# A change to a kernel

A Trainium2 kernel in raw Bass. Each change is traced through the code before it is run; then its result is given, and at the end why.

## The inputs

From the reference program:

~~~python
D_MODEL = 2048
BATCH = 1
SEQ = 256
DEPTH = 2
HEAD_DIM = 128
FOX_HEADS = 8
DSA_HEADS = 8
IDX_HEADS = 16
IDX_DIM = 64
IDX_TOPK_MAX = 256
SWA_HEADS = 32
SWA_KV_HEADS = 4
SWA_HEAD_DIM = 64
SWA_WINDOW = 128
Q_BLOCK = 128
DSA_Q_BLOCK = 64
ROPE_THETA = 10000.0
EPS = 1e-6
NEG = -1e30
FOX_W = FOX_HEADS * HEAD_DIM
DSA_W = DSA_HEADS * HEAD_DIM
SWA_W = SWA_HEADS * SWA_HEAD_DIM
SWA_KV_W = SWA_KV_HEADS * SWA_HEAD_DIM
EVEN_SPLITS = [FOX_W, FOX_W, FOX_W, FOX_W, FOX_HEADS,
               DSA_W, DSA_W, DSA_W, DSA_W,
               IDX_HEADS * IDX_DIM, IDX_DIM, IDX_HEADS]
EVEN_IN = sum(EVEN_SPLITS)
ODD_SPLITS = [SWA_W, SWA_KV_W, SWA_KV_W, SWA_W]
ODD_IN = sum(ODD_SPLITS)
N_EVEN = (DEPTH + 1) // 2
N_ODD = DEPTH // 2
kernel_name = "hybrid_fox_dsa_swa_gated"
_drawn_inputs = setup_inputs
def setup_inputs(seed: int = 0) -> dict:
    key = jax.random.key(seed)
    ks = jax.random.split(key, 13)
    nrm = lambda k, shape, s: jax.random.normal(k, shape, jnp.float32) * s
    gain = lambda k, shape: 1.0 + 0.02 * jax.random.normal(k, shape, jnp.float32)
    return {
        "x": nrm(ks[0], (BATCH, SEQ, D_MODEL), 1.0),
        "norm_even": gain(ks[1], (N_EVEN, D_MODEL)),
        "w_in_even": nrm(ks[2], (N_EVEN, D_MODEL, EVEN_IN), D_MODEL ** -0.5),
        "b_f_even": nrm(ks[3], (N_EVEN, FOX_HEADS), 0.1),
        "g_qk_fox": gain(ks[4], (N_EVEN, 2, HEAD_DIM)),
        "g_qk_dsa": gain(ks[5], (N_EVEN, 2, HEAD_DIM)),
        "g_kidx": gain(ks[6], (N_EVEN, IDX_DIM)),
        "w_out_even": nrm(ks[7], (N_EVEN, FOX_W + DSA_W, D_MODEL), (FOX_W + DSA_W) ** -0.5),
        "norm_odd": gain(ks[8], (N_ODD, D_MODEL)),
        "w_in_odd": nrm(ks[9], (N_ODD, D_MODEL, ODD_IN), D_MODEL ** -0.5),
        "g_qk_swa": gain(ks[10], (N_ODD, 2, SWA_HEAD_DIM)),
        "sinks": nrm(ks[11], (N_ODD, SWA_HEADS), 0.5),
        "w_out_odd": nrm(ks[12], (N_ODD, SWA_W, D_MODEL), SWA_W ** -0.5),
    }
def setup_inputs(seed=0):
    import zlib
    import numpy as np
    out = dict(_drawn_inputs(seed))
    spreads = {}
    factors = {'norm_even': 3.835,
     'b_f_even': 4.288,
     'g_qk_fox': 8.0,
     'g_qk_dsa': 8.0,
     'g_kidx': 6.165,
     'norm_odd': 8.0,
     'g_qk_swa': 8.0,
     'sinks': 33.726}
    for name, (base, spread) in spreads.items():
        noise = np.random.default_rng([zlib.crc32(name.encode()), seed]).standard_normal(out[name].shape)
        drawn = base * np.exp(spread * noise) if base else spread * noise
        out[name] = __import__('jax').numpy.asarray(drawn.astype(out[name].dtype))
    for name, factor in factors.items():
        out[name] = (out[name] * factor).astype(out[name].dtype)
    return out
~~~

## The kernel

This version passes the check below. Parts that the changes do not touch are left out, as marked.

~~~python
from contextlib import ExitStack
import concourse.bass as bass
from concourse import mybir
F32 = mybir.dt.float32
F32R = mybir.dt.float32r
ALU = mybir.AluOpType
ACT = mybir.ActivationFunctionType
AX = mybir.AxisListType
P = 128
T = 2
CW = 512
VK = 2
RAW = 4
HL = 4
LEAD = HL - 1
EPS = 1e-6
MASKED = 1e30
TAKEN = -3e38
BESIDE = (([1, 4, 7, 10], [3, 6, 9, 12], [4, 7, 10, 13], [5, 8, 11, 14]),
          ([0, 3, 6, 9], [2, 5, 8, 11], [3, 6, 9, 12], [5, 7, 10, 13]))
AT_END = (([0, 2, 4, 6], [2, 4, 6, 8], [3, 5, 7, 9], [4, 6, 8, 10]),
          ([-1, 2, 5, 8], [1, 4, 7, 10], [2, 5, 8, 11], [4, 7, 10, 12]))
class Steps:
    def __init__(self, eng, sem):
        self.eng, self.sem, self.n, self.base = eng, sem, 0, 0
    def did(self, instruction):
        instruction.then_inc(self.sem, 1)
        self.n += 1
    def settle(self):
        self.eng.wait_ge(self.sem, self.base + self.n)
    def enter(self, turn, per_turn):
        self.base, self.start, self.per = turn * per_turn, self.n, per_turn
    def leave(self, turns):
        assert self.n - self.start == self.per, (self.sem, self.n - self.start)
        self.n, self.base = self.start + self.per * turns, 0
def hybrid_trunk(nc, x, norm_even, w_in_even, b_f_even, g_qk_fox, g_qk_dsa, g_kidx, w_out_even,
                 norm_odd, w_in_odd, g_qk_swa, sinks, w_out_odd, rope, out):
    D = x.shape[2]
    KT = D // P
    OC = D // CW
    V = KT // VK
    EVEN = w_in_even.shape[2]
    H0, HD = 8, 128
    IH, ID = 16, 64
    SH, SKV, SD = 32, 4, 64
    TOPK = x.shape[1] // 4
# ... lines 47 to 49 left out
    IQ = DSA + 4 * FW
    IW = (EVEN - IQ) // 3
    IXW = IH * ID + ID + IH + H0
# ... lines 53 to 59 left out
    NCH = OUT1 + OC
# ... lines 61 to 63 left out
    with ctx:
        def sb(name, shape, dt=F32):
            return ctx.enter_context(nc.sbuf_tensor(name, shape, dt))
        def sem(name):
            return ctx.enter_context(nc.semaphore(name))
# ... lines 69 to 72 left out
        resid = sb("resid", [P, T, D])
        ixT = sb("ixT", [P, 8, T * P])
        bias = sb("bias", [P, 12, 3 * P])
# ... lines 76 to 78 left out
        qk = sb("qk", [P, T, CW])
        sq = sb("sq", [P, T, CW])
        tmp = sb("tmp", [P, T, CW])
        vals = sb("vals", [P, T, CW])
        gate = sb("gate", [P, T, CW])
        qT, kT = sb("qT", [P, 4, T * P]), sb("kT", [P, 4, T * P])
        prob = sb("prob", [P, 2, 2, 3 * P])
        ysb = sb("ysb", [P, 2, T, P])
        kT_now, v_now = sb("kT_now", [P, T * P]), sb("v_now", [P, T, SD])
# ... lines 88 to 95 stand in the diff
        one_c = cols(1)
        ssq = cols(8).rearrange("p (t c) -> p t c", t=T)
        ssum = cols(T)
        var, lnv, r0, na, nb, rinv = (cols(16) for _ in range(6))
        rstd, nrstd = cols(T), cols(T)
        negmax = cols(8).rearrange("p (b a t) -> p b a t", b=2, a=2)
        rowmax = cols(8).rearrange("p (b a t) -> p b a t", b=2, a=2)
        rowsum = cols(8).rearrange("p (b a t) -> p b a t", b=2, a=2)
        esink = cols(8).rearrange("p (b a t) -> p b a t", b=2, a=2)
        sinkdiff = cols(8).rearrange("p (b a t) -> p b a t", b=2, a=2)
        rsum = cols(4).rearrange("p (a t) -> p a t", a=2)
        sink_now = cols(8)
        sinks_b = cols(SH)
# ... lines 109 to 115 stand in the diff
        norm_rows = qT[0:2 * KT, 0, 0:P]
        rope_sb = kT[:, :, :].rearrange("p h n -> p (h n)")[:, 0:T * (HD + SD)].rearrange("p (t n) -> p t n", t=T)
        probT = ixT[:, :, :].rearrange("p h n -> p (h n)")[:, 0:2 * 3 * P].rearrange("p (a n) -> p a n", a=2)
        ix = resid[:, :, :].rearrange("p t d -> p (t d)")[:, 0:T * IXW].rearrange("p (t n) -> p t n", t=T)
        score = resid[:, :, :].rearrange("p t d -> p (t d)")[:, T * IXW:T * IXW + 3 * P]
        ikn = resid[:, :, :].rearrange("p t d -> p (t d)")[:, T * IXW + 3 * P:T * IXW + 3 * P + 512].rearrange(
            "p (t a d) -> p t a d", t=T, a=4)
        ikT = kT_now
        gains = qk[:, :, :].rearrange("p t n -> p (t n)")
        lf_b = [vals[:, :, :].rearrange("p t (h n) -> p t h n", h=4), gate[:, :, :].rearrange("p t (h n) -> p t h n", h=4)]
        ps_proj = [ctx.enter_context(nc.psum_tensor(f"ps_proj{i}", [P, CW], F32)) for i in range(4)]
        ps_s = ctx.enter_context(nc.psum_tensor("ps_s", [P, CW], F32))
# ... lines 128 to 134 stand in the diff
        out_stored = sem("out_stored")
        hi_ready, lo_ready, visit_done = sem("hi_ready"), sem("lo_ready"), sem("visit_done")
        chunk_read = sem("chunk_read")
        out_added = sem("out_added")
        consts_ready = sem("consts_ready")
        tables_ready = sem("tables_ready")
        norms_flipped, norms_ready = sem("norms_flipped"), sem("norms_ready")
        x_flipped, xhi_ready, xlo_ready = sem("x_flipped"), sem("xhi_ready"), sem("xlo_ready")
        squares_ready = sem("squares_ready")
        var_ready, root_ready = sem("var_ready"), sem("root_ready")
        rstd_ready = sem("rstd_ready")
        qk_read, qk_normed, qk_swapped, qk_ready = sem("qk_read"), sem("qk_normed"), sem("qk_swapped"), sem("qk_ready")
        qk_flipped, qkT_ready = sem("qk_flipped"), sem("qkT_ready")
        vals_ready, sig_ready, gate_ready = sem("vals_ready"), sem("sig_ready"), sem("gate_ready")
        scores_done, max_ready, prob_ready = sem("scores_done"), sem("max_ready"), sem("prob_ready")
        prob_flipped, probT_ready = sem("prob_flipped"), sem("probT_ready")
        pv_done, y_ready, y_flipped, yhi_ready, ylo_ready = (
            sem("pv_done"), sem("y_ready"), sem("y_flipped"), sem("yhi_ready"), sem("ylo_ready"))
        kv_picked, sinks_picked = sem("kv_picked"), sem("sinks_picked")
        ix_swapped, ix_roped, ix_flipped, ixT_ready = sem("ix_swapped"), sem("ix_roped"), sem("ix_flipped"), sem("ixT_ready")
        ik_swapped, ik_read = sem("ik_swapped"), sem("ik_read")
        logits_done, relu_ready, weighed = sem("logits_done"), sem("relu_ready"), sem("weighed")
        gate_abs, gate_soft, logf_ready, lfb_ready = sem("gate_abs"), sem("gate_soft"), sem("logf_ready"), sem("lfb_ready")
        cq_done, cq_ready, ck_done, ck_read = sem("cq_done"), sem("cq_ready"), sem("ck_done"), sem("ck_read")
        dve_did, act_did, pool_did = sem("dve_did"), sem("act_did"), sem("pool_did")
# ... lines 160 to 163 left out
        x_dram = x[0].rearrange("(t p) d -> p t d", p=P)
        out_dram = out[0].rearrange("(t p) d -> p t d", p=P)
        rope_dram = rope.rearrange("(t p) d -> p t d", p=P)
# ... lines 167 to 169 left out
        def landed_count(c, s):
            turns = 2 * c + s // RAW
            if isinstance(c, int) and c < GROUP0:
                return 16 * (turns + 1) + (16 * (turns - 3) if c == 2 else 0)
            return 16 * (turns + 1) + 32
        def event_of(kind, k=0):
            return {"rstd0": 0, "ik": 1, "even": 2 + k, "rstd1": 10, "kv": 11, "odd": 12 + k}[kind]
        block = ctx.enter_context(nc.Block())
# ... lines 178 to 184 stand in the diff
                                    src[:, k:k + VK, bass.ds(first_col, width)]).then_inc(w_landed[s % RAW], 16)
            def ring_free(c, s):
                if not isinstance(c, int) or V * c + s >= RAW:
                    sp.wait_ge(lo_ready, V * c + s - RAW + 1)
# ... lines 189 to 203 left out
            sp.wait_ge(weighed, 9 + 9)
            for c in range(OC):
                sp.dma_start(resid[:, :, c * CW:(c + 1) * CW], x_dram[:, :, c * CW:(c + 1) * CW]).then_inc(resid_landed, 16)
# ... lines 207 to 209 left out
            for s in range(V):
                ring_free(KV, s)
                weights(KV, s, w1, SH * SD)
            with sp.Fori(0, 4) as group:
                for part in range(2):
                    for s in range(V):
                        c = group * 2 + part + SWA0
                        ring_free(c, s)
                        weights(c, s, w1, group * CW + part * (SH * SD + 2 * SKV * SD))
# ... lines 219 to 235 stand in the diff
                        h, l = w_hi[:, s % HL, k, 0:width], w_lo[:, s % HL, k, 0:width]
# ... lines 237 to 242 stand in the diff
                    pe.wait_ge(*free)
                if isinstance(c, int) and c in (0, KV):
                    pe.wait_ge(xlo_ready, (V if c else 0) + s + 1)
# ... lines 246 to 263 stand in the diff
                    pe.wait_ge(qkT_ready, step)
                for b in range(2):
                    for t in range(T):
                        a = b * 2 * P + t * P
                        mm = nc.tensor.transpose(ps_t[:, a:a + P], qk[:, t, (2 * half + b) * P:(2 * half + b + 1) * P],
                                                 ident[:, :])
                mm.then_inc(qk_flipped, 1)
# ... lines 271 to 276 left out
            def scores_odd(n, j, group):
# ... lines 278 to 280 left out
                for a, bank in enumerate((ps_s, ps_t)):
                    r = slice(a * SD, (a + 1) * SD)
                    nc.tensor.matmul(bank[:, 0:P], qT[r, j, 0:P], kT_now[r, 0:P], start=True, stop=True)
                    mm = nc.tensor.matmul(bank[:, P:3 * P], qT[r, j, P:2 * P], kT_now[r, :], start=True, stop=True)
                mm.then_inc(scores_done, 1)
            def flip_prob(n, j, odd):
                pe.wait_ge(prob_ready, n + 1)
                for a in range(2 if odd else 1):
                    bank = (ps_p, ps_s)[a]
                    for b in range(3):
                        mm = nc.tensor.transpose(bank[:, b * P:(b + 1) * P], prob[:, j % 2, a, b * P:(b + 1) * P],
                                                 ident[:, :])
                mm.then_inc(prob_flipped, 1)
# ... lines 294 to 304 left out
            def pv_odd(n, j, group):
# ... lines 306 to 308 left out
                for a in range(2):
# ... lines 310 to 312 left out
                    mm = nc.tensor.matmul(o[1], probT[:, a, 2 * P:3 * P], v_now[:, 1, :], start=False, stop=True)
                mm.then_inc(pv_done, 1)
            def flip_y(n, j):
                pe.wait_ge(y_ready, n + 1)
                for t in range(T):
                    mm = nc.tensor.transpose(ps_o[:, 2 * P + t * P:2 * P + (t + 1) * P], ysb[:, j % 2, t, :], ident[:, :])
                mm.then_inc(y_flipped, 1)
            def attention(h, base, group, odd, stages=BESIDE):
                at = stages[odd]
                for j in range(4):
                    if h == at[3][j]:
                        flip_y(base + j, j)
                for j in range(4):
                    if h == at[2][j]:
                        (pv_odd if odd else pv_even)(base + j, j, group)
                for j in range(4):
                    if h == at[1][j]:
                        flip_prob(base + j, j, odd)
                for j in range(4):
                    if h == at[0][j]:
                        (scores_odd if odd else scores_even)(base + j, j, group)
            def output_stage(layer):
                c0 = OUT1 if layer else OUT0
                base = 16 * layer + 12
                for v, (c, s) in enumerate(OUT_ORDER):
# ... lines 338 to 341 left out
                    if s == 0 and c >= 2:
                        pe.wait_ge(out_added, OC * layer + c - 1)
                    if v == 0:
                        attention(-1, base, 3, layer == 1, AT_END)
                        pe.wait_ge(ylo_ready, base)
                    if s == 6 and c < 2:
                        pe.wait_ge(ylo_ready, base + 2)
                    if s == 7 and c < 2:
                        pe.wait_ge(ylo_ready, base + 4)
                    if layer == 0 and v == 20:
                        flip_x(1, 0)
                    if layer == 0 and v == 23:
                        flip_x(1, 1)
                    if layer == 0 and v == 29:
                        flip_x(1, 2)
                    project(c0 + v // V, v % V, (c0 + c) % 2, y_hi, y_lo, kt=VK * s, first=s == 0, last=s == 7)
# ... lines 358 to 366 stand in the diff
                        flip_x(0, (s + 1) // 2)
                    free = (None, (norms_ready, 1), (chunk_read, 1))[c]
                    chunk_visit(c, s, c % 2, free, chunk_width(c))
            pe.wait_ge(consts_ready, 2)
            for part in range(4):
                for s in range(V):
# ... lines 373 to 380 left out
                    if 5 <= h < 9:
# ... lines 382 to 386 left out
                        for b in range(2):
                            for t in range(T):
                                a = b * 2 * P + t * P
                                mm = nc.tensor.transpose(bank[:, a:a + P], ix[:, t, (2 * i + b) * P:(2 * i + b + 1) * P],
                                                         ident[:, :])
                        mm.then_inc(ix_flipped, 1)
                    if h == 9:
                        pe.wait_ge(ixT_ready, 2)
                        for t in range(T):
                            mm = nc.tensor.transpose(ps_t[:, t * P:(t + 1) * P],
                                                     ikn[:, t, 2:4, :].rearrange("p a d -> p (a d)"), ident[:, :])
                        mm.then_inc(ix_flipped, 1)
                    if 10 <= h < 14:
# ... lines 400 to 404 left out
                        for b in range(2):
# ... lines 406 to 409 left out
                            mm = nc.tensor.matmul(o[:, P:2 * P], lf[:, 1, hh % 4, :], tri[:, 0:P], start=False, stop=True)
                        mm.then_inc(ck_done, 1)
                    if 11 <= h < 19:
# ... lines 413 to 416 left out
                        for a, bank in enumerate((ps_s, ps_p)):
                            r = slice(a * ID, (a + 1) * ID)
                            nc.tensor.matmul(bank[:, 0:P], ixT[r, i, 0:P], ikT[r, 0:P], start=True, stop=True)
                            mm = nc.tensor.matmul(bank[:, P:3 * P], ixT[r, i, P:2 * P], ikT[r, :], start=True, stop=True)
                        mm.then_inc(logits_done, 1)
# ... lines 422 to 462 left out
        def _(act):
            own = Steps(act, act_did)
            def split_hi(c, s, width=CW):
                act.wait_ge(w_landed[s % RAW], landed_count(c, s))
                if not isinstance(c, int) or V * c + s >= HL:
                    act.wait_ge(visit_done, V * c + s - HL + 1)
                nc.scalar.activation(w_hi[:, s % HL, :, 0:width], w_raw[:, s % RAW, :, 0:width], ACT.Copy)\
                    .then_inc(hi_ready, 1)
            def ahead(c, s, next_width=CW):
                if s < V - LEAD:
                    split_hi(c, s + LEAD, chunk_width(c))
                else:
# ... lines 475 to 491 stand in the diff
                    i = nc.scalar.activation(tmp[:, t, :], resid[:, t, c * CW:(c + 1) * CW], ACT.Square,
                                             accum_out=ssq[:, t, c:c + 1])
                i.then_inc(squares_ready, 1)
            def root(e, n):
                act.wait_ge(var_ready, e + 1)
                own.did(nc.scalar.activation(lnv[:, 0:n], var[:, 0:n], ACT.Ln))
                own.settle()
                nc.scalar.activation(r0[:, 0:n], lnv[:, 0:n], ACT.Exp, scale=-0.5).then_inc(root_ready, 1)
            def read_index(c):
                act.wait_ge(visit_done, V * (c + 1))
# ... lines 502 to 508 left out
            def read_qk(c, bank, width, k, settled):
                act.wait_ge(visit_done, (c + 1) * V)
# ... lines 511 to 523 left out
            def read_vals(c, bank, at=0, width=CW):
                act.wait_ge(visit_done, (c + 1) * V)
# ... lines 526 to 529 left out
            def read_gate(c, bank):
                act.wait_ge(visit_done, (c + 1) * V)
# ... lines 532 to 542 left out
            def exp_scores(n, j, odd):
                act.wait_ge(max_ready, n + 1)
                for a in range(2 if odd else 1):
                    for t in range(T):
                        r = (slice(0, P), slice(P, 3 * P))[t]
                        i = nc.scalar.activation(prob[:, j % 2, a, r], prob[:, j % 2, a, r], ACT.Exp,
                                                 bias=negmax[:, j % 2, a, t:t + 1], accum_out=rowsum[:, j % 2, a, t:t + 1])
# ... lines 550 to 560 left out
            def attention(h, base, kt, odd, stages=BESIDE):
                at = stages[odd]
                for j in range(4):
                    if h == at[3][j]:
                        y_hi_part(base + j, kt + j)
                for j in range(4):
                    if h == at[1][j]:
                        move_probT(base + j, j, odd)
                for j in range(4):
                    if h == at[0][j] + 1:
                        exp_scores(base + j, j, odd)
            def output_stage(layer):
                c0 = OUT1 if layer else OUT0
                for v in range(len(OUT_ORDER)):
# ... lines 575 to 581 left out
                        act.wait_ge(sinks_picked, 4)
                    if v < 14:
                        attention(v, 16 * layer + 12, 12, layer == 1, AT_END)
                    if layer == 0:
# ... lines 586 to 616 stand in the diff
                        read_index(c - 1)
            for part in range(4):
                for s in range(V):
                    h = V * part + s
                    ahead(GROUP0 + part, s)
                    if h == 0:
# ... lines 623 to 627 left out
                        nc.scalar.activation(lzf, ezf, ACT.Ln, bias=one_c).then_inc(gate_soft, 1)
# ... lines 629 to 639 left out
                    if 11 <= h < 19:
                        i = h - 11
                        act.wait_ge(logits_done, i + 1)
                        if i >= 2:
                            act.wait_ge(weighed, i - 1)
# ... lines 645 to 682 left out
                            read_vals(c0 + 2, (GROUP0 + 2) % 2)
                own.leave(3)
            output_stage(0)
            for s in range(V):
# ... lines 687 to 692 stand in the diff
                    h = V * part + s
                    ahead(SWA0 + part, s)
                    if h == 0:
                        act.wait_ge(rstd_ready, 2)
                        read_qk(KV, KV % 2, SKV * SD, 8, 4)
                        read_vals(KV, KV % 2, SKV * SD, SKV * SD)
# ... lines 699 to 731 left out
        def _(dve):
            own = Steps(dve, dve_did)
            v_ = nc.vector
            def split_lo(c, s, width=CW):
                dve.wait_ge(hi_ready, V * c + s + 1)
                v_.tensor_tensor(w_lo[:, s % HL, :, 0:width], w_raw[:, s % RAW, :, 0:width],
                                 w_hi[:, s % HL, :, 0:width], ALU.subtract).then_inc(lo_ready, 1)
# ... lines 739 to 754 left out
            def variance(ss, n, count):
                own.settle()
                v_.tensor_scalar(var[:, 0:n], ss, 1.0 / count, EPS, ALU.mult, ALU.add).then_inc(var_ready, 1)
# ... lines 758 to 768 left out
            def stream_rstd(layer):
                dve.wait_ge(squares_ready, OC * (layer + 1))
# ... lines 771 to 773 left out
                v_.tensor_scalar(nrstd, rstd, -1.0, None, ALU.mult).then_inc(rstd_ready, 1)
# ... lines 775 to 782 left out
            def qk_norm(e, nh, dh):
# ... lines 784 to 786 left out
                v_.tensor_tensor(h, h, rinv[:, 0:n].unsqueeze(2).to_broadcast([P, n, dh]), ALU.mult).then_inc(qk_normed, 1)
# ... lines 788 to 791 left out
            def qk_rope(k, nh, dh, twice=False):
                dve.wait_ge(qk_swapped, k + 1)
                own.settle()
                if twice:
                    to = qk[:, :, :].rearrange("p t (h a d) -> p t h a d", a=2, d=dh)
# ... lines 797 to 799 left out
                else:
                    v_.tensor_tensor(heads(qk, nh, dh), heads(tmp, nh, dh), heads(sq, nh, dh), ALU.add).then_inc(qk_ready, 1)
# ... lines 802 to 808 left out
            def shift_scores_even(n, j, slot):
                dve.wait_ge(scores_done, n + 1)
                own.did(v_.tensor_tensor(prob[:, j % 2, 0, :], ps_s[:, 0:3 * P], bias[:, slot, :], ALU.subtract))
                own.settle()
                v_.tensor_reduce(negmax[:, j % 2, 0, 0:1], prob[:, j % 2, 0, 0:P], AX.X, ALU.max, negate=True)
                v_.tensor_reduce(negmax[:, j % 2, 0, 1:2], prob[:, j % 2, 0, P:3 * P], AX.X, ALU.max, negate=True)\
                    .then_inc(max_ready, 1)
            def shift_scores_odd(n, j):
# ... lines 817 to 828 left out
                v_.tensor_scalar(negmax[:, j % 2, :, :], rowmax[:, j % 2, :, :], -1.0, None, ALU.mult).then_inc(max_ready, 1)
# ... lines 830 to 849 left out
            def attention(h, base, slot, kt, odd, stages=BESIDE):
                at = stages[odd]
                for j in range(4):
                    if h == at[3][j]:
                        y_lo_part(base + j, kt + j)
                for j in range(4):
                    if h == at[2][j]:
                        make_y(base + j, j, odd)
                for j in range(4):
                    if h == at[0][j]:
# ... lines 860 to 866 stand in the diff
            def add_output(layer, c, done):
                dve.wait_ge(visit_done, done)
# ... lines 869 to 874 stand in the diff
            def output_stage(layer):
# ... lines 876 to 882 stand in the diff
                            add_output(layer, c, V * c0 + at)
                    if not (layer and v >= len(OUT_ORDER) - LEAD):
                        ahead(c0 + v // V, v % V)
# ... lines 886 to 898 stand in the diff
                    ahead(c, s, chunk_width(c + 1))
                    if c == 0 and s in (0, 2, 4):
                        x_lo_part(0, s // 2 + 1)
                    if c == 0 and s == 4:
# ... lines 903 to 908 stand in the diff
                    ahead(GROUP0 + part, s)
                    if h == 0:
                        dve.wait_ge(chunk_read, 3)
                        dve.wait_ge(consts_ready, 2)
                        dve.wait_ge(tables_ready, 1)
                        dve.wait_ge(small_landed, N_SMALL)
                        own.did(v_.tensor_tensor(ikn[:, :, 0, :], ik, ik, ALU.mult))
# ... lines 916 to 930 left out
                        v_.tensor_tensor(ikn[:, :, 2, :], ikn[:, :, 1, :], tab64_c[:, 1, :, :], ALU.mult).then_inc(ik_read, 1)
# ... lines 932 to 955 left out
                    if h == 4:
                        dve.wait_ge(cq_done, 1)
                        v_.tensor_copy(cq, ps_o[:, 0:2 * H0].rearrange("p (t h) -> p t h", t=T)).then_inc(cq_ready, 1)
# ... lines 959 to 980 left out
                    if 11 <= h < 19:
                        i0 = h - 11
                        dve.wait_ge(relu_ready, i0 + 1)
                        for a in range(2):
                            hh = 2 * i0 + a
                            own.settle()
                            if a == 0 and i0:
                                dve.wait_ge(weighed, i0)
# ... lines 989 to 997 left out
                        i.then_inc(weighed, 1)
# ... lines 999 to 1002 left out
                    if h == 2 * V + 4:
                        qk_cos(1, 4, HD, tab_c[:, 1])
                    if h == 2 * V + 5:
                        qk_rope(1, 4, HD)
                    if h == 19:
                        dve.wait_ge(weighed, 8)
                        own.did(v_.tensor_tensor(score[:, 0:P], score[:, 0:P], mask[:, 0:P], ALU.subtract))
# ... lines 1010 to 1034 stand in the diff
                own.enter(turn, 20)
                c0 = turn * 4 + GROUP0 + 4
                kind = (turn + 1) >> 1
                for part in range(4):
                    for s in range(V):
                        h = V * part + s
# ... lines 1041 to 1047 stand in the diff
                            if h == (1 + b) * V + 2 + b:
                                qk_norm(turn * 2 + event_of("even", 2 + b), 4, HD)
                            if h == (1 + b) * V + 4:
                                qk_cos(turn * 2 + 2 + b, 4, HD, tab_c[:, kind * 2 + b])
                            if h == (1 + b) * V + 6:
                                qk_rope(turn * 2 + 2 + b, 4, HD)
# ... lines 1054 to 1082 left out
            with dve.Fori(0, 3) as turn:
                own.enter(turn, 38)
                c0 = turn * 2 + SWA0 + 2
                for part in range(2):
                    for s in range(V):
                        h = V * part + s
                        ahead(c0 + part, s)
                        if h == 0:
# ... lines 1091 to 1097 stand in the diff
                            qk_norm(turn + event_of("odd", 1), 8, SD)
                        if h == V + 3:
                            qk_cos(turn + 10, 8, SD, tab64_c[:, 2])
                        if h == V + 5:
                            qk_rope(turn + 10, 8, SD)
# ... lines 1103 to 1106 left out
        def _(pool):
# ... lines 1108 to 1111 left out
            g.affine_select(out=ident[:, :], in_=ident[:, :], pattern=[[-1, P]], compare_op=ALU.is_equal, fill=0.0,
                            base=0, channel_multiplier=1).then_inc(consts_ready, 1)
            own.did(g.memset(tri, 1.0))
            own.did(g.memset(mask[:, :], 0.0))
            own.settle()
            g.memset(one_c, 1.0)
            own.did(g.affine_select(out=tri[:, 0:P], in_=tri[:, 0:P], pattern=[[1, P]], compare_op=ALU.is_ge, fill=0.0,
                                    base=0, channel_multiplier=-1))
            for b in (0, 2):
                own.did(g.affine_select(out=mask[:, b * P:(b + 1) * P], in_=mask[:, b * P:(b + 1) * P], pattern=[[-1, P]],
# ... lines 1122 to 1127 stand in the diff
                own.did(g.tensor_scalar(gains[:, at:at + w], gains[:, at:at + w], w ** -0.5, None, ALU.mult))
            own.settle()
            def table(tc, ts, at, dh, rope_at, roped=True, gained=True, signal=None):
                half = dh // 2
                if not roped:
                    own.did(g.tensor_copy(tc, gains[:, at:at + dh].unsqueeze(1).to_broadcast([P, T, dh])))
# ... lines 1134 to 1176 left out
            def swap(k, nh, dh, table):
                pool.wait_ge(qk_normed, k + 1)
                h = dh // 2
                src = qk[:, :, :].rearrange("p t n -> p (t n)")[:, 0:T * nh * dh].rearrange("p (t h d) -> p t h d", t=T, d=dh)
# ... lines 1181 to 1183 left out
                g.tensor_tensor(dst[:, :, :, h:dh], src[:, :, :, 0:h],
                                table[:, :, h:dh].unsqueeze(2).to_broadcast([P, T, nh, h]), ALU.mult).then_inc(qk_swapped, 1)
# ... lines 1186 to 1193 left out
            def pick(group):
# ... lines 1195 to 1200 left out
                g.tensor_copy(v_now[:, :, :], vals[:, :, bass.ds(group * SD, SD)]).then_inc(kv_picked, 1)
# ... lines 1202 to 1234 left out
~~~

## The check

Each version is built for the chip and then run in the instruction-level simulator with its race detector on. The run must end, and the outputs must be finite and agree with the reference within bounds. A version can fail by a data race, a semaphore race, a deadlock, NaN or inf, wrong values, a read of memory that it has not written, or a refusal by the build. The simulator fills memory that was never written with NaN and refuses most reads of bytes that still belong to an earlier tile. The race detector takes semaphore waits and drains, with what follows from them, as order. Queue order serves between TensorE's matmuls and transposes, except in the row-tile case below; on another engine it does not order a compute instruction's write after an earlier compute instruction's read, whatever the distance. It also counts as data races, when nothing orders them, two engines on one PSUM bank and 32-partition quadrant, reads included; two matmuls from different row tiles of one tiling mode into one bank and quadrant; and two Pool instructions in which different Q7 cores both read or both write the same 16 partitions, the cores being counted from each operand's start partition. A wait on an engine's compute instruction covers its earlier compute instructions. Most reads of SBUF or PSUM bytes last written under another tensor's name are refused, padding included.

## Change 1, to the kernel above

~~~diff
--- before.py
+++ after.py
@@ -88,8 +88,8 @@
         ident = sb("ident", [P, P])
         mask = sb("mask", [P, 3 * P])
         norms = sb("norms", [P, 2 * KT])
-        small = sb("small", [P, 360])
-        col = iter(range(0, 360))
+        small = sb("small", [P, 384])
+        col = iter(range(0, 384))
         def cols(n):
             a = [next(col) for _ in range(n)][0]
             return small[:, a:a + n]
@@ -109,7 +109,7 @@
         bf_b = cols(H0)
         zf, nzf, azf, mzf, ezf, lzf, logf = (cols(T * H0).rearrange("p (t h) -> p t h", t=T) for _ in range(7))
         cq = cols(T * H0).rearrange("p (t h) -> p t h", t=T)
-        top8 = cols(8)
+        top8 = cols(T * 8).rearrange("p (t n) -> p t n", t=T)
         ssumq = cols(16)
         spare = cols(1)
         tri = ysb[:, :, :, :].rearrange("p b t n -> p (b t n)")[:, 0:2 * P]
@@ -128,7 +128,7 @@
         ps_t = ctx.enter_context(nc.psum_tensor("ps_t", [P, CW], F32))
         ps_p = ctx.enter_context(nc.psum_tensor("ps_p", [P, CW], F32))
         ps_o = ctx.enter_context(nc.psum_tensor("ps_o", [P, CW], F32))
-        x_landed = [sem(f"x_landed{c}") for c in range(4)]
+        x_landed = [sem(f"x_landed{i}") for i in range(KT // 2)]
         small_landed, norms_landed = sem("small_landed"), sem("norms_landed")
         resid_landed = sem("resid_landed")
         w_landed = [sem(f"w_landed{i}") for i in range(RAW)]
@@ -178,7 +178,9 @@
         @block.sync
         def _(sp):
             def load_x(c):
-                sp.dma_start(resid[:, :, c * CW:(c + 1) * CW], x_dram[:, :, c * CW:(c + 1) * CW]).then_inc(x_landed[c], 16)
+                for i in (2 * c, 2 * c + 1):
+                    r = slice(i * 2 * P, (i + 1) * 2 * P)
+                    sp.dma_start(resid[:, :, r], x_dram[:, :, r]).then_inc(x_landed[i], 16)
             def weights(c, s, src, first_col, width=CW, at=0, k_tile=None):
                 k = VK * s if k_tile is None else k_tile
                 return sp.dma_start(w_raw[:, s % RAW, :, at:at + width],
@@ -219,17 +221,21 @@
             for v, (c, s) in enumerate(OUT_ORDER):
                 ring_free(OUT1 + v // V, v % V)
                 weights(OUT1, v % V, wo1, c * CW, k_tile=VK * s)
-            for c in range(OC):
+            for c in range(OC - 1):
                 sp.wait_ge(out_added, OC + c + 1)
                 sp.dma_start(out_dram[:, :, c * CW:(c + 1) * CW], resid[:, :, c * CW:(c + 1) * CW]).then_inc(out_stored, 16)
-            sp.wait_ge(out_stored, 16 * OC)
+            for t in range(T):
+                sp.wait_ge(out_added, 2 * OC + t)
+                sp.dma_start(out_dram[:, t, (OC - 1) * CW:], resid[:, t, (OC - 1) * CW:]).then_inc(out_stored, 16)
+            sp.wait_ge(out_stored, 16 * (OC + 1))
         @block.tensor
         def _(pe):
             def project(c, s, bank, acts_hi, acts_lo, kt=None, width=CW, first=False, last=False):
                 k0 = VK * s if kt is None else kt
                 pe.wait_ge(lo_ready, V * c + s + 1)
-                for k in range(VK):
-                    for t in range(T):
+                ending = V * c + s == V * NCH - 1 if isinstance(c, int) else False
+                for k, t in ([(k, t) for t in range(T) for k in range(VK)] if ending else
+                             [(k, t) for k in range(VK) for t in range(T)]):
                         o = ps_proj[2 * bank + t][:, 0:width]
                         a_hi = acts_hi[:, k0 + k, t * P:(t + 1) * P]
                         a_lo = acts_lo[:, k0 + k, t * P:(t + 1) * P]
@@ -237,6 +243,8 @@
                         nc.tensor.matmul(o, a_hi, h, start=first and k == 0, stop=False)
                         nc.tensor.matmul(o, a_hi, l, start=False, stop=False)
                         mm = nc.tensor.matmul(o, a_lo, h, start=False, stop=last and k == VK - 1)
+                        if ending and (k, t) == (VK - 1, 0):
+                            mm.then_inc(visit_done, 1)
                 mm.then_inc(visit_done, 1)
             def chunk_visit(c, s, bank, free=None, width=CW):
                 if s == 0 and free is not None:
@@ -246,18 +254,19 @@
                 project(c, s, bank, x_hi, x_lo, width=width, first=s == 0, last=s == V - 1)
             def flip_x(layer, c):
                 banks = (ps_s, ps_t) if c % 2 == 0 else (ps_p, ps_o)
-                if layer == 0:
-                    pe.wait_ge(x_landed[c], 16)
-                else:
+                if layer:
                     pe.wait_ge(out_added, c + 1)
                 if c >= 2:
                     pe.wait_ge(xlo_ready, V * layer + 2 * (c - 1))
                 for k in range(4):
+                    if layer == 0 and k % 2 == 0:
+                        pe.wait_ge(x_landed[2 * c + k // 2], 16)
                     for t in range(T):
                         a = (k % 2) * 2 * P + t * P
                         mm = nc.tensor.transpose(banks[k // 2][:, a:a + P],
                                                  resid[:, t, c * CW + k * P:c * CW + (k + 1) * P], ident[:, :])
-                mm.then_inc(x_flipped, 1)
+                    if k % 2:
+                        mm.then_inc(x_flipped, 1)
             def flip_qk(step, half):
                 pe.wait_ge(qk_ready, step // 2 + 1)
                 if not isinstance(step, int) or step >= 1:
@@ -358,9 +367,9 @@
                     if v < 14:
                         attention(v, base, 3, layer == 1, AT_END)
             pe.wait_ge(consts_ready, 1)
-            flip_x(0, 0)
             pe.wait_ge(norms_landed, 2 * 16)
             nc.tensor.transpose(ps_proj[3][:, 0:2 * KT], norm_rows, ident[0:2 * KT, 0:2 * KT]).then_inc(norms_flipped, 1)
+            flip_x(0, 0)
             for c in range(GROUP0):
                 for s in range(V):
                     if c == 0 and s in (1, 3, 5):
@@ -475,17 +484,15 @@
                     split_hi(c + 1, s + LEAD - V, next_width)
             def x_hi_part(layer, c):
                 banks = (ps_s, ps_t) if c % 2 == 0 else (ps_p, ps_o)
-                if layer == 0:
-                    act.wait_ge(x_landed[c], 16)
-                else:
-                    act.wait_ge(out_added, c + 1)
-                act.wait_ge(x_flipped, OC * layer + c + 1)
                 for k in range(4):
                     kt = 4 * c + k
+                    if k % 2 == 0:
+                        act.wait_ge(x_flipped, V * layer + 2 * c + k // 2 + 1)
                     i = nc.scalar.activation(x_hi[:, kt, :], banks[k // 2][:, (k % 2) * 2 * P:(k % 2 + 1) * 2 * P],
                                              ACT.Copy, scale=norms[:, KT * layer + kt:KT * layer + kt + 1])
                     if k % 2:
                         i.then_inc(xhi_ready, 1)
+            def squares(layer, c):
                 if OC * layer + c:
                     act.wait_ge(squares_ready, OC * layer + c)
                 for t in range(T):
@@ -586,31 +593,25 @@
                         for c, at in enumerate((20, 23, 29)):
                             if v == at:
                                 x_hi_part(1, c)
-            flat = qk[:, :, :].rearrange("p t n -> p (t n)")
-            act.preload_act_table_set("natural_log_exp_and_others")
+                                squares(1, c)
             for to, src in ((qT[0:KT, 0, 0:P], norm_even[0].rearrange("(k p) -> k p", p=P)),
                             (qT[KT:2 * KT, 0, 0:P], norm_odd[0].rearrange("(k p) -> k p", p=P))):
                 act.dma_start(to, src).then_inc(norms_landed, 16)
-            for to, src in ((rope_sb, rope_dram),
-                            (flat[:, 0:2 * HD], g_qk_fox.rearrange("a b d -> a (b d)")[0].partition_broadcast(P)),
-                            (flat[:, 2 * HD:4 * HD], g_qk_dsa.rearrange("a b d -> a (b d)")[0].partition_broadcast(P)),
-                            (flat[:, 4 * HD:4 * HD + ID], g_kidx[0].partition_broadcast(P)),
-                            (flat[:, 4 * HD + ID:4 * HD + ID + 2 * SD],
-                             g_qk_swa.rearrange("a b d -> a (b d)")[0].partition_broadcast(P)),
-                            (sinks_b, sinks[0].partition_broadcast(P)),
-                            (bf_b, b_f_even[0].partition_broadcast(P))):
-                act.dma_start(to, src).then_inc(small_landed, 16)
+            act.preload_act_table_set("natural_log_exp_and_others")
             act.wait_ge(norms_flipped, 1)
             nc.scalar.activation(norms[:, :], ps_proj[3][:, 0:2 * KT], ACT.Copy).then_inc(norms_ready, 1)
             act.wait_ge(norms_ready, 1)
+            split_hi(0, 0, IW)
             x_hi_part(0, 0)
-            for s in range(LEAD):
+            for s in range(1, LEAD):
                 split_hi(0, s, IW)
+            squares(0, 0)
             for c in range(GROUP0):
                 for s in range(V):
                     ahead(c, s, chunk_width(c + 1))
                     if c == 0 and s in (0, 2, 4):
                         x_hi_part(0, s // 2 + 1)
+                        squares(0, s // 2 + 1)
                     if c == 0 and s == 4:
                         root(event_of("rstd0"), T)
                     if c >= 1 and s == 0:
@@ -687,6 +688,7 @@
                 ahead(KV, s)
                 if s == 3:
                     x_hi_part(1, 3)
+                    squares(1, 3)
                     root(event_of("rstd1"), T)
             for part in range(2):
                 for s in range(V):
@@ -860,7 +862,7 @@
                         if odd:
                             shift_scores_odd(base + j, j)
                         else:
-                            shift_scores_even(base + j, j, slot + j)
+                            shift_scores_even(base + j, j, slot(j))
             def pick_sinks(group):
                 v_.tensor_copy(sink_now, sinks_b[:, bass.ds(group * 8, 8)]).then_inc(sinks_picked, 1)
                 dve.wait_ge(sinks_picked, group + 1)
@@ -869,6 +871,9 @@
                 if layer == 0 and c == 0:
                     dve.wait_ge(resid_landed, 16 * OC)
                 for t in range(T):
+                    if (layer, c, t) == (1, OC - 1, 1):
+                        i.then_inc(out_added, 1)
+                        dve.wait_ge(visit_done, done + 1)
                     r = resid[:, t, c * CW:(c + 1) * CW]
                     i = v_.tensor_tensor(r, ps_proj[2 * ((OUT1 if layer else OUT0) + c) % 4 + t][:, :], r, ALU.add)
                 i.then_inc(out_added, 1)
@@ -876,7 +881,7 @@
                 c0 = OUT1 if layer else OUT0
                 if layer:
                     pick_sinks(3)
-                    attention(-1, 28, 8, 12, True, AT_END)
+                    attention(-1, 28, None, 12, True, AT_END)
                 for v in range(len(OUT_ORDER)):
                     for c, at in enumerate((15, 16, 24)):
                         if v == at:
@@ -886,13 +891,14 @@
                     if v == 3 - layer:
                         make_gate(3 + 4 * layer, (c0 - 1) % 2)
                     if v < 14:
-                        attention(v, 16 * layer + 12, 8, 12, layer == 1, AT_END)
+                        attention(v, 16 * layer + 12, lambda j: H0, 12, layer == 1, AT_END)
                     if layer == 0:
                         for c, at in enumerate((20, 23, 29)):
                             if v == at:
                                 x_lo_part(1, c)
+            split_lo(0, 0, IW)
             x_lo_part(0, 0)
-            for s in range(LEAD):
+            for s in range(1, LEAD):
                 split_lo(0, s, IW)
             for c in range(GROUP0):
                 for s in range(V):
@@ -903,6 +909,7 @@
                         stream_rstd(0)
             ik = ix[:, :, IK:IK + ID]
             iw = ix[:, :, IWT:IWT + IH]
+            ROUND0 = 22
             for part in range(4):
                 for s in range(V):
                     h = V * part + s
@@ -1010,25 +1017,25 @@
                         v_.tensor_tensor(score[:, 2 * P:3 * P], score[:, 2 * P:3 * P], mask[:, 2 * P:3 * P], ALU.subtract)\
                             .then_inc(weighed, 1)
                         dve.wait_ge(weighed, 9)
-                    if 20 <= h < 20 + TOPK // 8:
-                        for r in (slice(0, P), slice(P, 3 * P)):
-                            own.did(v_.max(top8, score[:, r]))
-                            own.settle()
-                            i = v_.match_replace(score[:, r], top8, score[:, r], TAKEN)
-                            if r.start == 0:
+                    if ROUND0 <= h < ROUND0 + TOPK // 8:
+                        tiles = (slice(0, P), slice(P, 3 * P))
+                        for t, r in enumerate(tiles):
+                            i = v_.max(top8[:, t, :], score[:, r])
+                            own.did(i)
+                        own.settle()
+                        for t, r in enumerate(tiles):
+                            i = v_.match_replace(score[:, r], top8[:, t, :], score[:, r], TAKEN)
+                            if t == 0:
                                 own.did(i)
-                                own.settle()
                         i.then_inc(weighed, 1)
-                        dve.wait_ge(weighed, h - 10)
-                    if h == 28:
-                        for j in range(4):
-                            own.did(v_.tensor_scalar(bias[:, 8 + j, :], score[:, :], TAKEN / 2, MASKED, ALU.is_gt, ALU.mult))
                         own.settle()
-                        for j in range(4):
-                            own.did(v_.tensor_tensor(bias[:, 8 + j, 0:P], bias[:, 8 + j, 0:P], mask[:, 0:P], ALU.max))
-                            i = v_.tensor_tensor(bias[:, 8 + j, 2 * P:3 * P], bias[:, 8 + j, 2 * P:3 * P],
-                                                 mask[:, 2 * P:3 * P], ALU.max)
-                        i.then_inc(weighed, 1)
+                        dve.wait_ge(weighed, 10 + h - ROUND0)
+                    if h == ROUND0 + TOPK // 8:
+                        own.did(v_.tensor_scalar(bias[:, H0, :], score[:, :], TAKEN / 2, MASKED, ALU.is_gt, ALU.mult))
+                        own.settle()
+                        own.did(v_.tensor_tensor(bias[:, H0, 0:P], bias[:, H0, 0:P], mask[:, 0:P], ALU.max))
+                        v_.tensor_tensor(bias[:, H0, 2 * P:3 * P], bias[:, H0, 2 * P:3 * P], mask[:, 2 * P:3 * P],
+                                         ALU.max).then_inc(weighed, 1)
             dve.wait_ge(ck_read, 4)
             dve.wait_ge(weighed, 18)
             with dve.Fori(0, 3) as turn:
@@ -1041,7 +1048,7 @@
                         ahead(c0 + part, s)
                         if h == 3:
                             make_gate(turn, (GROUP0 + 3) % 2)
-                        attention(h, turn * 4, turn * 4, turn * 4, False)
+                        attention(h, turn * 4, lambda j: turn * 4 + j - (turn >> 1) * j, turn * 4, False)
                         for b in range(2):
                             if h == (1 + b) * V + 1 + b:
                                 qk_variance(turn * 2 + 2 + b, 4, HD)
@@ -1091,7 +1098,7 @@
                             pick_sinks(turn)
                         if h == 3:
                             make_gate(turn + 4, 1)
-                        attention(h, turn * 4 + 16, 0, turn * 4, True)
+                        attention(h, turn * 4 + 16, None, turn * 4, True)
                         if h == V + 1:
                             qk_variance(turn + 10, 8, SD)
                         if h == V + 2:
@@ -1122,6 +1129,15 @@
                                         compare_op=ALU.is_ge, fill=MASKED, base=0, channel_multiplier=1))
             g.affine_select(out=mask[:, P:2 * P], in_=mask[:, P:2 * P], pattern=[[1, P]],
                             compare_op=ALU.is_gt, fill=MASKED, base=0, channel_multiplier=-1).then_inc(consts_ready, 1)
+            for to, src in ((rope_sb, rope_dram),
+                            (gains[:, 0:2 * HD], g_qk_fox.rearrange("a b d -> a (b d)")[0].partition_broadcast(P)),
+                            (gains[:, 2 * HD:4 * HD], g_qk_dsa.rearrange("a b d -> a (b d)")[0].partition_broadcast(P)),
+                            (gains[:, 4 * HD:4 * HD + ID], g_kidx[0].partition_broadcast(P)),
+                            (gains[:, 4 * HD + ID:4 * HD + ID + 2 * SD],
+                             g_qk_swa.rearrange("a b d -> a (b d)")[0].partition_broadcast(P)),
+                            (sinks_b, sinks[0].partition_broadcast(P)),
+                            (bf_b, b_f_even[0].partition_broadcast(P))):
+                pool.dma_start(to, src).then_inc(small_landed, 16)
             pool.wait_ge(small_landed, N_SMALL)
             for at in (0, 2 * HD, 4 * HD + ID):
                 w = HD if at < 4 * HD else SD
~~~

### Trace

1. Hunks in order.
- `small` grows from 360 to 384 columns, and `top8` becomes [P, 2, 8].
- `x_landed` becomes `KT // 2` = 8 semaphores, and `load_x` issues two 256-column DMAs.
- The last output chunk is stored per token tile (`out_added`, `out_stored`).
- `project` reorders the very last visit and adds a `visit_done` increment.
- `flip_x` waits per half and increments `x_flipped` twice. The norms transpose moves ahead of it.
- `x_hi_part` waits on `x_flipped` per half, and `squares` is split out.
- The seven small DMAs move from ACT to Pool, and `split_hi(0, 0)` and `split_lo(0, 0)` move ahead of the x parts.
- `slot` becomes a callable, and `bias` uses one DSA slot (8).
- `add_output` signals in two parts.
- Top-k rounds move to h = 22..29, with the bias built at h = 30.

2. Columns of `small`: 1+8+2 = 11; six of 16 give 107; `rstd` and `nrstd` give 111; five of 8 give 151; `rsum` 155; `sink_now` 163; `sinks_b` 195; `bf_b` 203; seven of 16 give 315; `cq` 331; `top8` 347; `ssumq` 363; `spare` 364. That exceeds 360 and fits in 384. Growth is 96 bytes per partition.

3. x arrival. `load_x(c)` covers i = 2c and 2c+1, columns 512c to 512c+511. PE at k=0 waits for `x_landed[2c]` and at k=2 for `x_landed[2c+1]`. The columns read, `c * CW + k * P`, lie in those pieces for c = 0 and for c = 3 (i = 6, 7). Each semaphore has one DMA and a full wait of 16.

4. `x_flipped`: two per c, eight per layer. ACT waits for `V * layer + 2 * c + k // 2 + 1`, which is 1,2 for c=0; 7,8 for c=3; 9,10 for layer 1, c=0. These agree. After the first signal ACT reads `ps_s` while PE writes `ps_t`, which are different banks. At c=2, PE waits for `xlo_ready` 2, the count the passing code already used for both halves of c=0. The bank protection is therefore unchanged.

5. Does `squares` still have order for `resid` without the removed `x_landed` and `out_added` waits? It runs after `x_hi_part` has waited for the second `x_flipped`, which PE raises after waiting for both landings or for `out_added` c+1. The order follows transitively. The call for c=0 is delayed past three `split_hi`s. `stream_rstd(0)` needs `squares_ready` 4, and ACT issues squares 1, 2, 3 at s = 0, 2, 4 before its `root`. There is no cycle.

6. Startup cycles. PE waits for ident, then for `norms_landed`, whose two DMAs ACT issues first. ACT waits for `norms_flipped`, then does `split_hi(0,0)`, which needs only a weight DMA. DVE takes `split_lo(0,0)` on `hi_ready` 1, then x_lo. `ring_free` first waits for `lo_ready` 1, which now comes earlier. The norms transpose writes `ps_proj[3]`, which chunk 1 first uses behind `norms_ready`. Nothing closes a loop.

7. Small DMAs on Pool. Destinations are `rope_sb` (`kT`), `gains` (`qk`), `sinks_b` and `bf_b`. Pool's earlier writes go to `ident`, `ysb` (via `tri`), `mask` and `one_c`, all disjoint. No transfer transposes, so the Trainium skill's page on DMA allows them on the GpSimd queue. `pool.wait_ge(small_landed, N_SMALL)` follows before `gains` is scaled, and DVE waits for the same total. One total over the whole group cannot be met early by a subset. ACT's name `flat` is gone; whether an omitted ACT line uses it cannot be seen.

8. Top-k counts. TOPK = 64 gives eight rounds. `weighed` is 8 after h=18 and 9 at h=19. At h=22 the wait is 10, at h=29 it is 17, and the bias increment at h=30 makes 18. SP's `9 + 9` and DVE's 18 both agree, and h=30 is under 32.

9. Order inside a round. Both `max` instructions are counted and settled before either `match_replace` reads `top8`. The t=0 replace is counted, the t=1 replace raises `weighed`, and both are awaited before the next round. At h=22, `weighed` 9 covers the mask subtractions. RAW, WAR and WAW on `score` and `top8` are all closed; for RAW the Trainium skill's VectorE page says that its drain does not protect a same-engine read after write.

10. Can the later bias deadlock SP? At h=29 and 30, DVE's `ahead` splits GROUP0+4, slices 0 and 1, whereas old h=28 reached only slice 7 of GROUP0+3. If SP waited for `weighed` 18 before sending those weights, both sides would stop. The lines just before that wait are left out. What follows it on the page is `resid_landed` loads, three omitted lines and then KV weights, so the wait appears to stand late in the even layer, past the group loop. The suspicion stays a residual one and is not shown.

11. Bias slots. `turn * 4 + j - (turn >> 1) * j`: turn 0 gives 0..3, turn 1 gives 4..7, turn 2 gives 8 for every j. The output stage uses `H0` = 8. Slot 8 is fully written by the `tensor_scalar`, and its two masked blocks follow after a settle; slots 9..11 are not read in printed lines. Even with j=3 and the terms bounded separately, the index stays within 0..11. Subtracting one loop expression from another is not shown elsewhere in the printed lines. Odd callers pass None, and the odd branch never calls it.

12. Ending visit. V*NCH-1 occurs only at v=31 of layer 1, where c is an int. The order is (k,t) = (0,0),(1,0),(0,1),(1,1). The last t=0 matmul raises `visit_done` to V*NCH and the last t=1 matmul to V*NCH+1. Accumulation per bank is only regrouped, and `stop` still falls at k=1. The final `add_output` call is left out; a `done` of V*NCH fits its use. DVE then reads `ps_proj[2b]` while PE writes `ps_proj[2b+1]`, separate banks.

13. Stores. `out_added` is 4 after layer 0, 5..7 for chunks 0..2, then 8 after t=0 and 9 after t=1. SP waits for 5, 6, 7, 8, 9. Five stores make 80 = `16 * (OC + 1)`. The t=0 store reads other bytes than the t=1 add writes. In `add_output`, `i` at t=1 is still the t=0 add, so each add gets one increment.

14. Weighing. No printed line leaves a race, a bad count or an unwritten read. The riskiest new access is the DVE read of the t=0 bank during the last matmuls, closed by `mm.then_inc(visit_done, 1)` at `(VK - 1, 0)` and the separate bank for t=1. Remaining doubt is SP's unseen placement of the 18 wait (step 10) and the expression subtraction (step 11). The forecast is a pass.

Verdict before the run: it passes the check (chance of passing: 83 in 100).

### Result

The version passed the check.

## Why change 1 passed

A near version failed with a semaphore race:

~~~text
SemaphoreRace: PE (I-522) waits for semaphore $100 x_landed0 >= 16, which can be met by SP (I-52) (incremented it to 16) and also by SP (I-53) (incremented it to 32): on hardware the wait may pass after either.
~~~

From that version to this one (the hunks that bear on the fault; 9 others are left out):

~~~diff
--- before.py
+++ after.py
@@ -129,5 +129,5 @@
         ps_p = ctx.enter_context(nc.psum_tensor("ps_p", [P, CW], F32))
         ps_o = ctx.enter_context(nc.psum_tensor("ps_o", [P, CW], F32))
-        x_landed = [sem(f"x_landed{c}") for c in range(4)]
+        x_landed = [sem(f"x_landed{i}") for i in range(KT // 2)]
         small_landed, norms_landed = sem("small_landed"), sem("norms_landed")
         resid_landed = sem("resid_landed")
@@ -179,7 +179,7 @@
         def _(sp):
             def load_x(c):
-                for a in (0, CW // 2):
-                    r = slice(c * CW + a, c * CW + a + CW // 2)
-                    sp.dma_start(resid[:, :, r], x_dram[:, :, r]).then_inc(x_landed[c], 16)
+                for i in (2 * c, 2 * c + 1):
+                    r = slice(i * 2 * P, (i + 1) * 2 * P)
+                    sp.dma_start(resid[:, :, r], x_dram[:, :, r]).then_inc(x_landed[i], 16)
             def weights(c, s, src, first_col, width=CW, at=0, k_tile=None):
                 k = VK * s if k_tile is None else k_tile
@@ -261,5 +261,5 @@
                 for k in range(4):
                     if layer == 0 and k % 2 == 0:
-                        pe.wait_ge(x_landed[c], 16 * (k // 2 + 1))
+                        pe.wait_ge(x_landed[2 * c + k // 2], 16)
                     for t in range(T):
                         a = (k % 2) * 2 * P + t * P
~~~

The easiest place to break was the split of `load_x` into two DMAs per chunk, so that `flip_x` can start on the first half. Two DMAs in flight need their completions told apart when a wait is meant for the first alone. This version gives each half its own semaphore: `x_landed = [sem(f"x_landed{i}") for i in range(KT // 2)]`, raised by `.then_inc(x_landed[i], 16)` and awaited by `pe.wait_ge(x_landed[2 * c + k // 2], 16)`. Each of the eight gets one DMA, and the wait asks for its full 16.

The near version raised `x_landed[c]` from both halves and waited for `16 * (k // 2 + 1)`. Its message names that: the PE wait on `x_landed0 >= 16` "can be met by SP (I-52)" and "also by SP (I-53)". The second half may supply the count, so PE could transpose columns that have not landed. The rule comes from the message, and the Trainium skill's DMA page supports it: with two DMAs in flight on one semaphore, engine completions of the later fill the earlier's count, and nothing orders DMAs across the engines.

The near version already had `pe.wait_ge` per half, so the semaphore per half is what cures this message. The nine other hunks are left out, so what they change is not shown; they are marked as not bearing on the fault.

On a chip. No chip run of this version is shown, and a pass in the simulator leaves that open.

The trace in hindsight. The forecast was right. Step 3 decided it: "Each semaphore has one DMA and a full wait of 16", which is exactly what the near version lacked. Step 14 ranked the early read of the t=0 output bank as riskiest; the near version's fault lay in step 3's lines instead.

Recounted and sound: `small` at 364 columns, `x_flipped` 1 to 8 and from 9, `weighed` 9, 10, 17, 18, and `out_stored` 80. One clause of step 11 is false: "Odd callers pass None". The output stage passes `lambda j: H0` for layer 1 too; the odd branch never calls it, so the step's conclusion stands.

Steps 5, 7, 10 and 12 rested partly on left-out lines. The pass settles, for the build and simulator, step 10's doubt over where SP waits for `weighed` 18, step 11's over `turn * 4 + j - (turn >> 1) * j`, step 7's over `flat`, and step 12's over the final `done`.

To carry over. When one DMA is split in two so that a consumer can start on the first half, check that each half raises its own semaphore, unless the second half's increment is ordered after the first wait or after the first half's increment; without that order, a shared one with waits for 16 and 32 lets the second half's completion meet the first wait.
